# A change to a kernel

A Trainium2 kernel in Tile. Each change is traced through the code before it is run; then its result is given, and at the end why.

## The inputs

From the reference program:

~~~python
D_MODEL = 1024
BATCH = 1
SEQ = 4096
DEPTH = 1
HEAD_DIM = 64
SB_HEADS = 8
SW_HEADS = 8
SW_KV_HEADS = 2
SB_WIDTH = SB_HEADS * HEAD_DIM
SW_WIDTH = SW_HEADS * HEAD_DIM
SW_KV_WIDTH = SW_KV_HEADS * HEAD_DIM
MIX_WIDTH = SB_WIDTH + SW_WIDTH
WINDOW = 128
BLOCK = 128
RMS_EPS = 1e-6
NEG_INF = -1e30
IN_SPLIT_SIZES = (SB_WIDTH, SB_WIDTH, SB_WIDTH, SB_WIDTH, SW_WIDTH, SW_KV_WIDTH, SW_KV_WIDTH, SW_WIDTH)
IN_WIDTH = 4 * SB_WIDTH + 2 * SW_WIDTH + 2 * SW_KV_WIDTH
kernel_name = "hymba_stickbreak_swa_sink_adaln"
_drawn_inputs = setup_inputs
def setup_inputs(seed: int = 0) -> dict:
    key = jax.random.key(seed)
    ks = jax.random.split(key, 11)
    D = D_MODEL
    x = jax.random.normal(ks[0], (BATCH, SEQ, D), jnp.float32)
    c = jax.random.normal(ks[1], (BATCH, D), jnp.float32)
    w_ada = jax.random.normal(ks[2], (DEPTH, D, 3 * D), jnp.float32) * (0.5 * D ** -0.5)
    b_ada = jax.random.normal(ks[3], (DEPTH, 3 * D), jnp.float32) * 0.01
    norm_g = 1.0 + 0.01 * jax.random.normal(ks[4], (DEPTH, D), jnp.float32)
    w_in = jax.random.normal(ks[5], (DEPTH, D, IN_WIDTH), jnp.float32) * (D ** -0.5)
    sinks = jax.random.normal(ks[6], (DEPTH, SW_HEADS), jnp.float32) * 0.5
    w_out = jax.random.normal(ks[7], (DEPTH, MIX_WIDTH, D), jnp.float32) * (MIX_WIDTH ** -0.5)
    final_g = 1.0 + 0.01 * jax.random.normal(ks[8], (D,), jnp.float32)
    return {"x": x, "c": c, "w_ada": w_ada, "b_ada": b_ada, "norm_g": norm_g,
            "w_in": w_in, "sinks": sinks, "w_out": w_out, "final_g": final_g}
def setup_inputs(seed=0):
    import zlib
    import numpy as np
    out = dict(_drawn_inputs(seed))
    spreads = {}
    factors = {'b_ada': 8.0, 'norm_g': 8.0, 'sinks': 200.0, 'final_g': 200.0}
    for name, (base, spread) in spreads.items():
        noise = np.random.default_rng([zlib.crc32(name.encode()), seed]).standard_normal(out[name].shape)
        drawn = base * np.exp(spread * noise) if base else spread * noise
        out[name] = __import__('jax').numpy.asarray(drawn.astype(out[name].dtype))
    for name, factor in factors.items():
        out[name] = (out[name] * factor).astype(out[name].dtype)
    return out
~~~

## The kernel

This version passes the check below. Parts that the changes do not touch are left out, as marked.

~~~python
from contextlib import ExitStack
import concourse.bass as bass
import concourse.tile as tile
from concourse import mybir
from concourse._compat import with_exitstack
F32 = mybir.dt.float32
F16 = mybir.dt.float16
BF16 = mybir.dt.bfloat16
I32 = mybir.dt.int32
AF = mybir.ActivationFunctionType
ALU = mybir.AluOpType
PSUM = bass.MemoryType.PSUM
DRAM = bass.MemoryType.DRAM
D = 1024
KD = D // 128
NCH = 26
SBQ, SBK, SBV, SBG, SWQ, SWK, SWV, SWG = 0, 4, 8, 12, 16, 20, 21, 22
T = 512
NB = T // 128
EPS = 1e-6
HS = 16.0
WS = 1024.0
PROJ = 1.0 / (HS * WS)
# ... lines 24 to 29 stand in the diff
        self.tc, self.nc = tc, tc.nc
        self.x, self.c, self.w_ada, self.b_ada, self.norm_g = x[0], c, w_ada[0], b_ada, norm_g
        self.w_in, self.sinks, self.w_out, self.final_g, self.out = w_in[0], sinks, w_out[0], final_g, out[0]
# ... lines 33 to 35 left out
    def open_const(self, ctx):
# ... lines 37 to 39 left out
        d = ctx.enter_context(tc.tile_pool(name="dram", bufs=1, space=DRAM))
        self.wsc = [d.tile([128, KD, 2, 128], F16, name=f"wsc{i}") for i in range(NCH)]
# ... lines 42 to 48 stand in the diff
        self.s16 = p.tile([128, KD], F32, name="s16")
        self.sink = p.tile([128, 8], F32, name="sink")
        self.nsink = p.tile([128, 8], F32, name="nsink")
        self.mh = p.tile([128, 1], F32, name="mh")
        self.alive = p.tile([128, 4], F32, name="alive")
# ... lines 54 to 60 stand in the diff
    def mm(self):
        return self.P["mm"].tile([128, 512], F32, tag="mm", name="mm")
    def setup_small(self):
        nc = self.nc
        P = self.P
# ... lines 66 to 70 left out
        nc.gpsimd.affine_select(out=self.ident, in_=self.ident, pattern=[[-1, 128]],
                                compare_op=ALU.not_equal, fill=1.0, base=0, channel_multiplier=1)
        nc.vector.memset(self.mh, -0.5)
        nc.vector.memset(self.alive, 0.0)
        ps = self.mm()
        nc.tensor.transpose(ps[:, 0:40], rows[:, :], self.ident[0:40, 0:40])
        col = self.const.tile([128, 40], F32, name="col")
        nc.vector.tensor_copy(col, ps[:, 0:40])
        cond = self.const.tile([128, KD], F32, name="cond")
# ... lines 80 to 106 stand in the diff
        nc.vector.tensor_scalar(out=self.nsink, in0=self.sink, scalar1=-1.0, scalar2=None, op0=ALU.mult)
# ... lines 108 to 119 stand in the diff
                                fill=0.0, base=-128, channel_multiplier=-1)
# ... lines 121 to 143 stand in the diff
        nc.sync.dma_start(out=st, in_=self.w_in[:, c * 128:(c + 1) * 128].rearrange("(k p) n -> p k n", p=128))
        nc.scalar.activation(dst[:, :, 0, :], st, AF.Copy, scale=WS)
        nc.vector.scalar_tensor_tensor(out=dst[:, :, 1, :], in0=st, scalar=WS, in1=dst[:, :, 0, :],
                                       op0=ALU.mult, op1=ALU.subtract)
        nc.sync.dma_start(out=self.wsc[c][:], in_=dst)
    def w_prefetch(self, s, c):
        nc = self.nc
        t = self.P["w"].tile([128, KD, 2, 128], F16, tag="w", name="w")
        if self.wfirst and s == 0:
            self.split_chunk(c, t)
# ... lines 154 to 159 stand in the diff
        self.split_chunk(SWV, self.wv[:, :, :, 512:640])
    def rinv(self, ssq):
        nc = self.nc
        r = self.P["sm"].tile([128, 1], F32, tag="r", name="r")
# ... lines 164 to 189 stand in the diff
            for j in range(2):
                for i in range(2):
                    kk = k + j
                    nc.tensor.transpose(ps[:, j * 256 + i * 128: j * 256 + (i + 1) * 128],
                                        st[2 * g + i][:, kk * 128:(kk + 1) * 128], self.ident)
            h = self.P["h32"].tile([128, 2, 256], F32, tag="h32", name="h32")
            for j in range(2):
                kk = k + j
                nc.scalar.activation(h[:, j, :], ps[:, j * 256:(j + 1) * 256], AF.Identity,
                                     bias=self.s16[:, kk:kk + 1], scale=self.a16[:, kk:kk + 1])
# ... lines 200 to 210 stand in the diff
        items = []
        def part(k0):
            if k0 == 0:
                st["ps"] = self.mm()
                self.advance_w()
            w, hT, ps = self.wq[(s, c)], self.hT[s], st["ps"]
            for k in range(k0, k0 + 2):
                for i, (a, b) in enumerate(PASSES):
                    nc.tensor.matmul(out=ps, lhsT=w[:, k, a, :], rhs=hT[:, k, b, :],
                                     start=(k == 0 and i == 0), stop=(k == KD - 1 and i == 2))
            if k0 == KD - 2:
                evac(ps)
                del self.wq[(s, c)]
# ... lines 224 to 292 stand in the diff
        P = self.P
        sw = pair >= 4
        kkey = (s, 4) if sw else (s, pair)
        kt, q = self.k[kkey], self.q[(s, pair)]
        kp = self.kp[4 if sw else pair]
        z = P["z"].tile([128, 4, 256], F32, tag="z", name="z")
        for h in range(2):
# ... lines 300 to 319 stand in the diff
            nc.scalar.activation(nb, z, AF.Sigmoid, scale=-0.125)
            nc.scalar.activation(be, z, AF.Sigmoid, scale=0.125)
            nc.gpsimd.affine_select(out=be[:, :, 128:256], in_=be[:, :, 128:256], pattern=[[0, 4], [-1, 128]],
                                    compare_op=ALU.is_ge, fill=0.0, base=-1, channel_multiplier=1)
            d1 = self.d1.rearrange("p u n -> p (u n)")[:, ::-1]
            nbf = nb.rearrange("p u n -> p (u n)")[:, ::-1]
            nc.vector.tensor_tensor_scan(out=nbf, data0=nbf, data1=d1, initial=1.0, op0=ALU.mult, op1=ALU.max)
            if self.general:
                nc.vector.tensor_copy(self.carry[:, 2 * g:2 * g + 2, 2 * pair:2 * pair + 2].rearrange("p i h -> p h i"),
                                      nb[:, :, 0].rearrange("p (h i) -> p h i", i=2))
# ... lines 330 to 336 stand in the diff
            nm = P["sm"].tile([128, 4], F32, tag="nm", name="nm")
            sm = P["sm"].tile([128, 4], F32, tag="smm", name="smm")
            es = P["sm"].tile([128, 4], F32, tag="es", name="es")
            h0 = (pair - 4) * 2
            first = (s == 0 and g == 0 and not self.general)
            for u in range(4):
# ... lines 343 to 350 stand in the diff
                if c0:
                    nc.gpsimd.memset(p[:, u, 0:128], 0.0)
                nc.scalar.activation(p[:, u, c0:256], sp[:, u, c0:256], AF.Exp, scale=-1.0, bias=nm[:, u:u + 1],
                                     accum_out=sm[:, u:u + 1])
# ... lines 355 to 357 left out
            nc.scalar.activation(es, es, AF.Exp)
            nc.vector.tensor_tensor(out=sm, in0=sm, in1=es, op=ALU.add)
            nc.vector.reciprocal(sm, sm)
# ... lines 361 to 383 stand in the diff
            v = self.v[vb]
            for i, (a, e) in enumerate(PASSES):
# ... lines 386 to 390 left out
        cols = slice(g * 256, (g + 1) * 256)
# ... lines 392 to 395 left out
    def gate(self, s, pair, g, pv):
        nc = self.nc
        if g == 0:
            self.yT[(s, pair)] = self.P["yT"].tile([128, 2, T], F16, tag="yT", name="yT")
        y = self.yT[(s, pair)]
        cols = slice(g * 256, (g + 1) * 256)
        y32 = self.P["y32"].tile([128, 256], F32, tag="y32", name="y32")
        nc.vector.tensor_tensor(out=y32, in0=pv, in1=self.g[(s, pair)][:, cols], op=ALU.mult)
        nc.vector.tensor_copy(y[:, 0, cols], y32)
        nc.gpsimd.tensor_tensor(out=y[:, 1, cols], in0=y32, in1=y[:, 0, cols], op=ALU.subtract)
    def o_items(self, s, tb, row0):
        nc = self.nc
        st = {}
        items = []
        rows = bass.ds(row0 + tb * 128, 128)
        def part(n, m0):
            if n == 0 and m0 == 0:
                st["x"] = self.f32t()
                nc.sync.dma_start(out=st["x"], in_=self.x[rows, :])
            if m0 == 0:
                st["ps"] = self.mm()
            ps = st["ps"]
            for m in range(m0, m0 + 2):
                y = self.yT[(s, m)]
                for i, (a, b) in enumerate(PASSES):
                    nc.tensor.matmul(out=ps, lhsT=y[:, a, tb * 128:(tb + 1) * 128],
                                     rhs=self.wo[:, m, b, n * 512:(n + 1) * 512],
                                     start=(m == 0 and i == 0), stop=(m == 7 and i == 2))
            if m0 == 6:
                xt = st["x"]
                sl = slice(n * 512, (n + 1) * 512)
# ... lines 427 to 436 stand in the diff
            for m0 in range(0, 8, 2):
                items.append((1300.0, lambda n=n, m0=m0: part(n, m0)))
        return items
    def advance_w(self):
        if self.wpos < len(self.worder):
            s, c = self.worder[self.wpos]
            self.wpos += 1
            self.w_prefetch(s, c)
    def main(self):
# ... lines 446 to 471 stand in the diff
        self.groups = []
        def add(items, after=-1):
            for ns, f in items:
                fill.append((ns, f, after))
        def pair_groups(s, pair):
            for g in range(2):
                self.groups.append((len(fill), s, pair, g))
# ... lines 479 to 547 stand in the diff
            while done_s3[0] < after or (t < nt and due[t] <= start[i] and ready(t, i)):
                run_tick(t)
# ... lines 550 to 554 left out
    def reach_flag(self):
        nc = self.nc
        m = self.P["sm"].tile([128, 1], F32, tag="ssq", name="am")
        nc.vector.tensor_reduce(out=m, in_=self.alive, op=ALU.max, axis=mybir.AxisListType.X)
        ps = self.mm()
        nc.tensor.transpose(ps[0:1, 0:128], m, self.ident)
        nc.vector.tensor_reduce(out=m[0:1], in_=ps[0:1, 0:128], op=ALU.max, axis=mybir.AxisListType.X)
        self.flag = self.const.tile([1, 1], I32, name="flag")
        nc.vector.tensor_scalar(out=self.flag, in0=m[0:1], scalar1=0.0, scalar2=None, op0=ALU.is_gt)
# ... lines 564 to 579 stand in the diff
            d1 = P["d1"].tile([128, 4, 129], F32, tag="d1", name="d1o")
            zz = z[:, 4 * e:4 * e + 4, :]
            cr = self.carry[:, qb, 4 * e:4 * e + 4]
# ... lines 583 to 586 left out
            nc.scalar.activation(be, zz, AF.Sigmoid, scale=0.125)
            nbf = nb.rearrange("p u n -> p (u n)")[:, ::-1]
            d1f = d1.rearrange("p u n -> p (u n)")[:, ::-1]
# ... lines 590 to 600 stand in the diff
                for h in range(2):
# ... lines 602 to 605 left out
        nc.vector.tensor_tensor(out=acc, in0=pv, in1=acc, op=ALU.add)
    def run_general(self, ctx):
# ... lines 608 to 634 stand in the diff
        with tc.For_i(0, NS, 1) as s:
            self.hT, self.q, self.k, self.g, self.v, self.yT, self.wq = {}, {}, {}, {}, {}, {}, {}
            self.worder, self.wpos = [], 0
            row0 = s * T
            def chunk(c, evac):
                self.w_prefetch("G", c)
                run(self.chunk_items("G", c, evac))
            def attend(pair):
# ... lines 643 to 653 stand in the diff
            chunk(SWK, self.evac_k("G", 4, "ksw"))
# ... lines 655 to 658 left out
            for p in range(4):
                chunk(SBK + p, self.evac_k("G", p, "ksb"))
# ... lines 661 to 669 stand in the diff
            with tc.For_i(0, s * NB + 2, 1) as jj:
                for qb in range(NB):
                    idx = nc.s_assert_within(s * NB - jj + (qb + 1), 0, NS * NB + 2,
                                             skip_runtime_bounds_check_because="jj is at most s * NB + 1")
                    self.older(qb, idx)
            for p in range(4):
                for g in range(2):
                    self.gate("G", p, g, self.acc[:, p, g * 256:(g + 1) * 256])
            for tb in range(NB):
# ... lines 679 to 689 stand in the diff
        kn.open_work(wctx, "", BUFS)
# ... lines 691 to 700 stand in the diff
    import concourse.bacc as _bacc
# ... lines 702 to 704 left out
    for name in _INS:
        a = _np.ascontiguousarray(inputs[name])
        arrays[f"in_{name}_dram"] = a
        args.append(nc.dram_tensor(f"in_{name}_dram", a.shape, mybir.dt.from_np(a.dtype), kind="ExternalInput").ap())
    args.append(nc.dram_tensor("out_0_dram", tuple(inputs["x"].shape), F32, kind="ExternalOutput").ap())
# ... lines 710 to 713 left out
~~~

## The check

Each version is built for the chip and then run in the instruction-level simulator with its race detector on. The run must end, and the outputs must be finite and agree with the reference within bounds. A version can fail by a data race, a semaphore race, a deadlock, NaN or inf, wrong values, a read of memory that it has not written, or a refusal by the build. The simulator fills memory that was never written with NaN and refuses most reads of bytes that still belong to an earlier tile. Tile gives a tile its slot at its first write; tiles of one tag take their slots in the order in which the code first writes them, while other ready work may be reordered; a deadlock over slots is found when the kernel is built.

## Change 1, to the kernel above

~~~diff
--- before.py
+++ after.py
@@ -24,6 +24,7 @@
 YS = 1.0 / 16.0
 OUTS = 1.0 / (YS * WS)
 NEG = -1e30
+TICK = 5200.0
 PASSES = ((0, 0), (0, 1), (1, 0))
 class Kern:
     def __init__(self, tc, x, c, w_ada, b_ada, norm_g, w_in, sinks, w_out, final_g, out):
@@ -42,7 +43,7 @@
         self.ident = p.tile([128, 128], F32, name="ident")
         self.wo = p.tile([128, KD, 2, D], F16, name="wo")
         self.wv = p.tile([128, KD, 2, 640], F16, name="wv")
-        self.bias = p.tile([128, 8, 256], BF16, name="bias")
+        self.bias = p.tile([128, 256], BF16, name="bias")
         self.d1 = p.tile([128, 4, 256], BF16, name="d1")
         self.fg = p.tile([128, D], F32, name="fg")
         self.a16 = p.tile([128, KD], F32, name="a16")
@@ -54,7 +55,7 @@
     def open_work(self, ctx, sfx, bufs):
         self.P = {}
         for nm, n in bufs.items():
-            kw = dict(space=PSUM) if nm in ("mm", "z", "wt", "pv") else {}
+            kw = dict(space=PSUM) if nm in ("mm", "z", "pv") else {}
             self.P[nm] = ctx.enter_context(self.tc.tile_pool(name=nm + sfx, bufs=n, **kw))
     def f32t(self):
         return self.P["f"].tile([128, D], F32, tag="f", name="f")
@@ -80,27 +81,53 @@
         nc.scalar.activation(cond, col[:, 0:8], AF.Sigmoid)
         nc.vector.tensor_tensor(out=cond, in0=cond, in1=col[:, 0:8], op=ALU.mult)
         self.col, self.cond = col, cond
-    def setup_mod(self, which):
-        nc = self.nc
+    def mod_load(self, which, j, st):
+        c0 = which * D + j * 128
+        self.nc.sync.dma_start(out=st, in_=self.w_ada[:, c0:c0 + 128].rearrange("(k p) n -> p k n", p=128))
+    def mod_mm(self, ps, j, st):
+        for k in range(KD):
+            self.nc.tensor.matmul(out=ps[:, j:j + 1], lhsT=st[:, k, :], rhs=self.cond[:, k:k + 1],
+                                  start=(k == 0), stop=(k == KD - 1))
+    def mod_add(self, which, ps):
         mod = self.const.tile([128, KD], F32, name=f"mod{which}")
+        o = 16 + which * KD
+        self.nc.vector.tensor_tensor(out=mod, in0=ps[:, 0:KD], in1=self.col[:, o:o + KD], op=ALU.add)
+        return mod
+    def setup_x0(self):
+        nc = self.nc
+        stage = self.wo.rearrange("p m e n -> p m (e n)").bitcast(F32).rearrange("p m (k n) -> p m k n", n=128)
+        xs = [self.x_load(self.x[b * 128:(b + 1) * 128, :]) for b in range(2)]
+        for j in range(KD):
+            self.mod_load(1, j, stage[:, j])
+        xs += [self.x_load(self.x[b * 128:(b + 1) * 128, :]) for b in range(2, NB)]
+        xT = self.P["hT"].tile([128, KD, T], F32, tag="hT", name="xT")
+        for t in xs:
+            self.x_norm(t)
+        for k in range(KD):
+            ps = self.mm()
+            for b in range(NB):
+                nc.tensor.transpose(ps[:, b * 128:(b + 1) * 128], xs[b][:, k * 128:(k + 1) * 128], self.ident)
+            nc.vector.tensor_copy(xT[:, k, :], ps)
         ps = self.P["pv"].tile([128, 512], F32, tag="pv", name="modps")
         for j in range(KD):
-            st = self.f32t().rearrange("p (k n) -> p k n", n=128)
-            c0 = which * D + j * 128
-            nc.sync.dma_start(out=st, in_=self.w_ada[:, c0:c0 + 128].rearrange("(k p) n -> p k n", p=128))
-            for k in range(KD):
-                nc.tensor.matmul(out=ps[:, j:j + 1], lhsT=st[:, k, :], rhs=self.cond[:, k:k + 1],
-                                 start=(k == 0), stop=(k == KD - 1))
-        o = 16 + which * KD
-        nc.vector.tensor_tensor(out=mod, in0=ps[:, 0:KD], in1=self.col[:, o:o + KD], op=ALU.add)
-        return mod
-    def setup_ah(self):
-        nc = self.nc
-        scale = self.setup_mod(1)
+            self.mod_mm(ps, j, stage[:, j])
+        scale = self.mod_add(1, ps)
         nc.vector.tensor_scalar(out=self.a16, in0=scale, scalar1=1.0, scalar2=HS, op0=ALU.add, op1=ALU.mult)
         nc.vector.tensor_tensor(out=self.a16, in0=self.a16, in1=self.col[:, 8:16], op=ALU.mult)
-        shift = self.setup_mod(0)
+        for j in range(KD):
+            self.mod_load(0, j, stage[:, j])
+        ps = self.P["pv"].tile([128, 512], F32, tag="pv", name="modps")
+        for j in range(KD):
+            self.mod_mm(ps, j, stage[:, j])
+        shift = self.mod_add(0, ps)
         nc.vector.tensor_scalar(out=self.s16, in0=shift, scalar1=HS, scalar2=None, op0=ALU.mult)
+        self.advance_w()
+        hT = self.hT[0] = self.P["hT"].tile([128, KD, 2, T], F16, tag="hT", name="hT")
+        for k in range(KD):
+            nc.scalar.activation(xT[:, k, :], xT[:, k, :], AF.Identity, bias=self.s16[:, k:k + 1],
+                                 scale=self.a16[:, k:k + 1])
+            nc.vector.tensor_copy(hT[:, k, 0, :], xT[:, k, :])
+            nc.vector.tensor_tensor(out=hT[:, k, 1, :], in0=xT[:, k, :], in1=hT[:, k, 0, :], op=ALU.subtract)
     def setup_masks(self):
         nc = self.nc
         nc.sync.dma_start(out=self.sink, in_=self.sinks.to_broadcast([128, 8]))
@@ -108,12 +135,10 @@
         rel = self.P["y32"].tile([128, 256], F32, tag="y32", name="rel")
         nc.gpsimd.iota(rel, pattern=[[-1, 256]], base=128, channel_multiplier=1,
                        allow_small_or_imprecise_dtypes=True)
-        for h in range(8):
-            nc.vector.tensor_scalar(out=self.bias[:, h, :], in0=rel, scalar1=-8.0 * 2.0 ** -(h + 1), scalar2=None,
-                                    op0=ALU.mult)
-        nc.gpsimd.affine_select(out=self.bias, in_=self.bias, pattern=[[0, 8], [-1, 256]], compare_op=ALU.is_ge,
+        nc.vector.tensor_scalar(out=self.bias, in0=rel, scalar1=-1.0, scalar2=None, op0=ALU.mult)
+        nc.gpsimd.affine_select(out=self.bias, in_=self.bias, pattern=[[-1, 256]], compare_op=ALU.is_ge,
                                 fill=NEG, base=128, channel_multiplier=1)
-        nc.gpsimd.affine_select(out=self.bias, in_=self.bias, pattern=[[0, 8], [1, 256]], compare_op=ALU.is_ge,
+        nc.gpsimd.affine_select(out=self.bias, in_=self.bias, pattern=[[1, 256]], compare_op=ALU.is_ge,
                                 fill=NEG, base=-1, channel_multiplier=-1)
         nc.gpsimd.memset(self.d1, 1.0)
         nc.gpsimd.affine_select(out=self.d1, in_=self.d1, pattern=[[0, 4], [1, 256]], compare_op=ALU.is_ge,
@@ -121,23 +146,41 @@
     def setup_wo_items(self):
         nc = self.nc
         st = {}
-        def gate():
-            gate = self.setup_mod(2)
-            gb = self.f32t()
-            for k in range(KD):
-                gc = self.P["h32"].tile([128, 128], F32, tag="h32", name="gc")
-                nc.vector.tensor_copy(gc, gate[:, k:k + 1].to_broadcast([128, 128]))
-                ps = self.P["pv"].tile([128, 512], F32, tag="pv", name="gps")
-                nc.tensor.matmul(out=ps[:, 0:128], lhsT=gc, rhs=self.ident, start=True, stop=True)
-                nc.vector.tensor_copy(gb[:, k * 128:(k + 1) * 128], ps[:, 0:128])
-            st["gb"] = gb
-        def wo(m):
-            t = self.f32t()
-            nc.sync.dma_start(out=t, in_=self.w_out[m * 128:(m + 1) * 128, :])
+        def view(t):
+            return t.rearrange("p (k n) -> p k n", n=128)
+        def load(i):
+            if i >= 2 * KD:
+                return
+            t = st[i] = self.f32t()
+            if i < KD:
+                self.mod_load(2, i, view(t))
+            else:
+                nc.sync.dma_start(out=t, in_=self.w_out[(i - KD) * 128:(i - KD + 1) * 128, :])
+        def gates(i):
+            if i == 0:
+                st["ps"] = self.P["pv"].tile([128, 512], F32, tag="pv", name="modps")
+            self.mod_mm(st["ps"], i, view(st.pop(i)))
+            if i == KD - 1:
+                gate = self.mod_add(2, st["ps"])
+                gb = st["gb"] = self.fg
+                for k in range(KD):
+                    gc = self.P["y32"].tile([128, 128], F32, tag="y32", name="gc")
+                    nc.vector.tensor_copy(gc, gate[:, k:k + 1].to_broadcast([128, 128]))
+                    ps = self.P["pv"].tile([128, 512], F32, tag="pv", name="gps")
+                    nc.tensor.matmul(out=ps[:, 0:128], lhsT=gc, rhs=self.ident, start=True, stop=True)
+                    nc.vector.tensor_copy(gb[:, k * 128:(k + 1) * 128], ps[:, 0:128])
+        def wo(i):
+            t = st.pop(i)
+            m = i - KD
             nc.vector.scalar_tensor_tensor(out=t, in0=t, scalar=WS, in1=st["gb"], op0=ALU.mult, op1=ALU.mult)
             nc.scalar.activation(self.wo[:, m, 0, :], t, AF.Copy)
             nc.vector.tensor_tensor(out=self.wo[:, m, 1, :], in0=t, in1=self.wo[:, m, 0, :], op=ALU.subtract)
-        return [(0.0, gate)] + [(0.0, lambda m=m: wo(m)) for m in range(KD)]
+        def first():
+            load(0)
+        def step(i):
+            load(i + 1)
+            gates(i) if i < KD else wo(i)
+        return [(0.0, first)] + [(0.0, lambda i=i: step(i)) for i in range(2 * KD)] + [(0.0, self.load_fg)]
     def split_chunk(self, c, dst):
         nc = self.nc
         st = self.f32t().rearrange("p (k n) -> p k n", n=128)
@@ -154,6 +197,8 @@
         else:
             nc.sync.dma_start(out=t, in_=self.wsc[c][:])
         self.wq[(s, c)] = t
+    def load_fg(self):
+        self.nc.sync.dma_start(out=self.fg, in_=self.final_g.unsqueeze(0).to_broadcast([128, D]))
     def split_wv(self):
         for i in range(4):
             self.split_chunk(SBV + i, self.wv[:, :, :, i * 128:(i + 1) * 128])
@@ -164,26 +209,29 @@
         nc.gpsimd.tensor_scalar(out=r, in0=ssq, scalar1=1.0 / D, scalar2=EPS, op0=ALU.mult, op1=ALU.add)
         nc.gpsimd.tensor_tensor(out=r, in0=r, in1=self.mh, op=ALU.pow)
         return r
-    def x_norm(self, src):
-        nc = self.nc
+    def x_load(self, src):
         xt = self.f32t()
-        nc.sync.dma_start(out=xt, in_=src)
+        self.nc.sync.dma_start(out=xt, in_=src)
+        return xt
+    def ssq(self, xt):
         junk = self.P["h32"].tile([128, D], BF16, tag="h32", name="junk")
         ssq = self.P["sm"].tile([128, 1], F32, tag="ssq", name="ssq")
-        nc.scalar.activation(junk, xt, AF.Square, accum_out=ssq)
-        r = self.rinv(ssq)
-        nc.vector.tensor_scalar(out=xt, in0=xt, scalar1=r, scalar2=None, op0=ALU.mult)
-        return xt
+        self.nc.scalar.activation(junk, xt, AF.Square, accum_out=ssq)
+        return self.rinv(ssq)
+    def x_norm(self, xt):
+        r = self.ssq(xt)
+        self.nc.vector.tensor_scalar(out=xt, in0=xt, scalar1=r, scalar2=None, op0=ALU.mult)
     def x_items(self, s, row0):
         nc = self.nc
-        items = []
         st = {}
         def load(g):
             if g == 0:
                 self.hT[s] = self.P["hT"].tile([128, KD, 2, T], F16, tag="hT", name="hT")
-            for i in range(2):
-                b = 2 * g + i
-                st[b] = self.x_norm(self.x[bass.ds(row0 + b * 128, 128), :])
+            for b in (2 * g, 2 * g + 1):
+                st[b] = self.x_load(self.x[bass.ds(row0 + b * 128, 128), :])
+        def norm(g):
+            for b in (2 * g, 2 * g + 1):
+                self.x_norm(st[b])
         def tr(g, k):
             hT = self.hT[s]
             ps = self.mm()
@@ -200,11 +248,11 @@
             cols = slice(g * 256, (g + 1) * 256)
             nc.vector.tensor_copy(hT[:, k:k + 2, 0, cols], h)
             nc.gpsimd.tensor_tensor(out=hT[:, k:k + 2, 1, cols], in0=h, in1=hT[:, k:k + 2, 0, cols], op=ALU.subtract)
+        out = []
         for g in range(2):
-            items.append((0.0, lambda g=g: load(g)))
-            for k in range(0, KD, 2):
-                items.append((440.0, lambda g=g, k=k: tr(g, k)))
-        return items
+            out.append(([(0.0, lambda g=g: load(g))], [(0.0, lambda g=g: norm(g))],
+                        [(440.0, lambda g=g, k=k: tr(g, k)) for k in range(0, KD, 2)]))
+        return out
     def chunk_items(self, s, c, evac):
         nc = self.nc
         st = {}
@@ -224,69 +272,77 @@
         for k0 in range(0, KD, 2):
             items.append((1300.0, lambda k0=k0: part(k0)))
         return items
-    def split_heads(self, ps, dst):
-        nc = self.nc
-        nc.scalar.activation(dst[0:64, 0], ps[0:64], AF.Copy, scale=PROJ)
-        nc.scalar.activation(dst[64:128, 1], ps[64:128], AF.Copy, scale=PROJ)
-        nc.vector.scalar_tensor_tensor(out=dst[64:128, 0], in0=ps[0:64], scalar=PROJ, in1=dst[0:64, 0],
+    def split_heads(self, ps, dst, scale=(PROJ, PROJ)):
+        nc = self.nc
+        a, b = scale
+        nc.scalar.activation(dst[0:64, 0], ps[0:64], AF.Copy, scale=a)
+        nc.scalar.activation(dst[64:128, 1], ps[64:128], AF.Copy, scale=b)
+        nc.vector.scalar_tensor_tensor(out=dst[64:128, 0], in0=ps[0:64], scalar=a, in1=dst[0:64, 0],
                                        op0=ALU.mult, op1=ALU.subtract)
-        nc.vector.scalar_tensor_tensor(out=dst[0:64, 1], in0=ps[64:128], scalar=PROJ, in1=dst[64:128, 1],
+        nc.vector.scalar_tensor_tensor(out=dst[0:64, 1], in0=ps[64:128], scalar=b, in1=dst[64:128, 1],
                                        op0=ALU.mult, op1=ALU.subtract)
     def evac_q(self, s, pair):
         def f(ps):
-            t = self.P["q"].tile([128, 2, T], F16, tag="q", name="q")
-            self.split_heads(ps, t)
+            nc = self.nc
+            t = self.P["q"].tile([128, 2, 2, T], F16, tag="q", name="q")
+            h = 2 * (pair - 4)
+            self.split_heads(ps, t[:, 0], (PROJ, PROJ) if pair < 4 else (PROJ * 2.0 ** (h - 2), PROJ * 2.0 ** (h - 1)))
+            nc.sync.dma_start(out=t[0:64, 1], in_=t[64:128, 0])
+            nc.sync.dma_start(out=t[64:128, 1], in_=t[0:64, 0])
             self.q[(s, pair)] = t
         return f
     def evac_k(self, s, pair, pool):
         def f(ps):
-            nc = self.nc
-            t = self.P[pool].tile([128, 2, 2, T], F16, tag=pool, name=pool)
-            self.split_heads(ps, t[:, 0])
-            nc.sync.dma_start(out=t[0:64, 1], in_=t[64:128, 0])
-            nc.sync.dma_start(out=t[64:128, 1], in_=t[0:64, 0])
+            t = self.P[pool].tile([128, 2, T], F16, tag=pool, name=pool)
+            self.split_heads(ps, t)
             self.k[(s, pair)] = t
         return f
     def evac_g(self, s, pair):
         def f(ps):
             nc = self.nc
             t = self.P["gs"].tile([128, T], F32, tag="gs", name="gs")
-            if pair < 4:
-                nc.scalar.activation(t, ps, AF.Sigmoid, scale=PROJ)
-            else:
-                nc.scalar.activation(t, ps, AF.Exp, scale=-PROJ)
-                nc.vector.tensor_scalar(out=t, in0=t, scalar1=1.0, scalar2=None, op0=ALU.add)
-                nc.vector.reciprocal(t, t)
+            nc.scalar.activation(t, ps, AF.Sigmoid, scale=PROJ)
             nc.vector.scalar_tensor_tensor(out=t, in0=ps, scalar=PROJ * YS / WS, in1=t, op0=ALU.mult, op1=ALU.mult)
             self.g[(s, pair)] = t
         return f
     def v_items(self, s, blk0):
         nc = self.nc
-        items = []
         st = {}
+        def evac(ps, tb, cols):
+            if tb not in st:
+                st[tb] = self.v[blk0 + tb] = self.P["v"].tile([128, 2, 640], F16, tag="v", name="v")
+            else:
+                self.vready.add(blk0 + tb)
+            t = st[tb]
+            nc.scalar.activation(t[:, 0, cols], ps, AF.Copy, scale=PROJ)
+            nc.vector.scalar_tensor_tensor(out=t[:, 1, cols], in0=ps, scalar=PROJ, in1=t[:, 0, cols],
+                                           op0=ALU.mult, op1=ALU.subtract)
         def part(tb, k0):
             if k0 == 0:
-                st["a"], st["b"] = self.mm(), self.mm()
-            hT, a_, b_ = self.hT[s], st["a"], st["b"]
-            cols = slice(tb * 128, (tb + 1) * 128)
+                st["ps"] = self.mm()
+            hT, ps = self.hT[s], st["ps"]
             for k in range(k0, k0 + 2):
                 for i, (b, a) in enumerate(PASSES):
-                    s0, s1 = (k == 0 and i == 0), (k == KD - 1 and i == 2)
-                    nc.tensor.matmul(out=a_, lhsT=hT[:, k, b, cols], rhs=self.wv[:, k, a, 0:512], start=s0, stop=s1)
-                    nc.tensor.matmul(out=b_[:, 0:128], lhsT=hT[:, k, b, cols], rhs=self.wv[:, k, a, 512:640],
-                                     start=s0, stop=s1)
+                    nc.tensor.matmul(out=ps, lhsT=hT[:, k, b, tb * 128:(tb + 1) * 128], rhs=self.wv[:, k, a, 0:512],
+                                     start=(k == 0 and i == 0), stop=(k == KD - 1 and i == 2))
             if k0 == KD - 2:
-                t = self.P["v"].tile([128, 2, 640], F16, tag="v", name="v")
-                nc.scalar.activation(t[:, 0, 0:512], a_, AF.Copy, scale=PROJ)
-                nc.scalar.activation(t[:, 0, 512:640], b_[:, 0:128], AF.Copy, scale=PROJ)
-                nc.vector.scalar_tensor_tensor(out=t[:, 1, 0:512], in0=a_, scalar=PROJ, in1=t[:, 0, 0:512],
-                                               op0=ALU.mult, op1=ALU.subtract)
-                nc.vector.scalar_tensor_tensor(out=t[:, 1, 512:640], in0=b_[:, 0:128], scalar=PROJ,
-                                               in1=t[:, 0, 512:640], op0=ALU.mult, op1=ALU.subtract)
-                self.v[blk0 + tb] = t
+                evac(ps, tb, slice(0, 512))
+        def shared(tb):
+            hT = self.hT[s]
+            if tb == 0:
+                st["sw"] = self.mm()
+            ps = st["sw"][:, tb * 128:(tb + 1) * 128]
+            for k in range(KD):
+                for i, (b, a) in enumerate(PASSES):
+                    nc.tensor.matmul(out=ps, lhsT=hT[:, k, b, tb * 128:(tb + 1) * 128], rhs=self.wv[:, k, a, 512:640],
+                                     start=(k == 0 and i == 0), stop=(k == KD - 1 and i == 2))
+            if tb == NB - 1:
+                for b in range(NB):
+                    evac(st["sw"][:, b * 128:(b + 1) * 128], b, slice(512, 640))
+        items = []
         for tb in range(NB):
-            for k0 in range(0, KD, 2):
-                items.append((1640.0, lambda tb=tb, k0=k0: part(tb, k0)))
+            items.append([(1300.0, lambda tb=tb, k0=k0: part(tb, k0)) for k0 in range(0, KD, 2)])
+        items.append([(1350.0, lambda tb=tb: shared(tb)) for tb in range(NB)])
         return items
     def att_s1(self, s, pair, g, st):
         nc = self.nc
@@ -300,20 +356,21 @@
             kh = (pair - 4) // 2 if sw else h
             for i in range(2):
                 qb = 2 * g + i
-                lhs = q[:, h, qb * 128:(qb + 1) * 128]
+                cols = slice(qb * 128, (qb + 1) * 128)
                 o = z[:, h * 2 + i, :]
                 if qb == 0:
                     for j in range(2):
-                        nc.tensor.matmul(out=o[:, 0:128], lhsT=lhs, rhs=kp[:, j, kh, :], start=(j == 0), stop=(j == 1))
+                        nc.tensor.matmul(out=o[:, 0:128], lhsT=q[:, j, h, cols], rhs=kp[:, kh, :],
+                                         start=(j == 0), stop=(j == 1))
                     for j in range(2):
-                        nc.tensor.matmul(out=o[:, 128:256], lhsT=lhs, rhs=kt[:, j, kh, 0:128],
+                        nc.tensor.matmul(out=o[:, 128:256], lhsT=q[:, j, h, cols], rhs=kt[:, kh, 0:128],
                                          start=(j == 0), stop=(j == 1))
                 else:
                     for j in range(2):
-                        nc.tensor.matmul(out=o, lhsT=lhs, rhs=kt[:, j, kh, (qb - 1) * 128:(qb + 1) * 128],
+                        nc.tensor.matmul(out=o, lhsT=q[:, j, h, cols], rhs=kt[:, kh, (qb - 1) * 128:(qb + 1) * 128],
                                          start=(j == 0), stop=(j == 1))
         if g == 0 and (not sw or pair == 7):
-            nc.sync.dma_start(out=kp, in_=kt[:, :, :, T - 128:T])
+            nc.sync.dma_start(out=kp, in_=kt[:, :, T - 128:T])
         if not sw:
             nb = P["nb"].tile([128, 4, 256], F32, tag="nb", name="nb")
             be = P["beta"].tile([128, 4, 256], F32, tag="beta", name="beta")
@@ -330,7 +387,7 @@
             elif s * NB + 2 * g >= 2:
                 nc.vector.tensor_tensor(out=self.alive, in0=self.alive, in1=nb[:, :, 0], op=ALU.max)
             nc.vector.tensor_tensor(out=be[:, :, 0:255], in0=be[:, :, 0:255], in1=nb[:, :, 1:256], op=ALU.mult)
-            st["w"] = be
+            w = be
         else:
             sp = P["nb"].tile([128, 4, 256], F32, tag="nb", name="sp")
             p = P["beta"].tile([128, 4, 256], F32, tag="beta", name="p")
@@ -343,8 +400,8 @@
                 h = h0 + u // 2
                 c0 = 128 if (first and u % 2 == 0) else 0
                 bias = self.bias0 if (self.general and g == 0 and u % 2 == 0) else self.bias
-                nc.vector.tensor_tensor_reduce(out=sp[:, u, c0:256], in0=z[:, u, c0:256], in1=bias[:, h, c0:256],
-                                               scale=-0.125, scalar=self.nsink[:, h:h + 1], op0=ALU.add, op1=ALU.min,
+                nc.vector.tensor_tensor_reduce(out=sp[:, u, c0:256], in0=z[:, u, c0:256], in1=bias[:, c0:256],
+                                               scale=-2.0 ** -(h + 1), scalar=self.nsink[:, h:h + 1], op0=ALU.add, op1=ALU.min,
                                                accum_out=nm[:, u:u + 1])
             for u in range(4):
                 c0 = 128 if (first and u % 2 == 0) else 0
@@ -361,23 +418,21 @@
             for u in range(4):
                 nc.gpsimd.tensor_scalar(out=p[:, u, :], in0=p[:, u, :], scalar1=sm[:, u:u + 1], scalar2=1.0,
                                         op0=ALU.mult, op1=ALU.mult)
-            st["w"] = p
-    def att_s2(self, s, pair, g, st):
-        nc = self.nc
-        w = st["w"]
-        wt = self.P["wt"].tile([128, 2, 512], F32, tag="wt", name="wt")
-        for h in range(2):
-            for c in range(4):
-                nc.tensor.transpose(wt[:, h, c * 128:(c + 1) * 128],
-                                    w[:, h * 2 + c // 2, (c % 2) * 128:(c % 2 + 1) * 128], self.ident)
-        wT = self.P["wT"].tile([128, 2, 2, 512], F16, tag="wT", name="wT")
-        nc.scalar.activation(wT[:, 0], wt, AF.Copy, scale=WS)
-        nc.vector.scalar_tensor_tensor(out=wT[:, 1], in0=wt, scalar=WS, in1=wT[:, 0], op0=ALU.mult, op1=ALU.subtract)
-        st["wT"] = wT
+            w = p
+        self.split_w(w.rearrange("p u n -> p (u n)"), st)
+    def split_w(self, w, st):
+        nc = self.nc
+        t = st["w"] = self.P["w16"].tile([128, 2, D], F16, tag="w16", name="w16")
+        nc.scalar.activation(t[:, 0], w, AF.Copy, scale=WS)
+        nc.vector.scalar_tensor_tensor(out=t[:, 1], in0=w, scalar=WS, in1=t[:, 0], op0=ALU.mult, op1=ALU.subtract)
+    def att_s2(self, st):
+        wT = st["wT"] = self.P["wT"].tile([128, 2, KD, 128], F16, tag="wT", name="wT")
+        for e in range(2):
+            self.nc.sync.dma_start_transpose(out=wT[:, e], in_=st["w"][:, e, :])
     def att_s3(self, s, pair, g, st, blk0):
         nc = self.nc
         sw = pair >= 4
-        wT = st["wT"]
+        wT = st["wT"].rearrange("p e (h c) n -> p e h (c n)", h=2)
         pv = self.P["pv"].tile([128, 256], F32, tag="pv", name="pv")
         b = blk0 + 2 * g
         for n, (vb, c0, c1, o0) in enumerate(((b, 128, 384, 0), (b - 1, 0, 128, 0), (b + 1, 384, 512, 128))):
@@ -427,10 +482,7 @@
                 nc.vector.scalar_tensor_tensor(out=xt[:, sl], in0=ps, scalar=OUTS, in1=xt[:, sl],
                                                op0=ALU.mult, op1=ALU.add)
                 if n == 1:
-                    junk = self.P["h32"].tile([128, D], BF16, tag="h32", name="junk")
-                    ssq = self.P["sm"].tile([128, 1], F32, tag="ssq", name="ssq")
-                    nc.scalar.activation(junk, xt, AF.Square, accum_out=ssq)
-                    r = self.rinv(ssq)
+                    r = self.ssq(xt)
                     nc.vector.scalar_tensor_tensor(out=xt, in0=xt, scalar=r, in1=self.fg, op0=ALU.mult, op1=ALU.mult)
                     nc.sync.dma_start(out=self.out[rows, :], in_=xt)
         for n in range(2):
@@ -446,26 +498,21 @@
         nc = self.nc
         NS = self.NS
         self.hT, self.q, self.k, self.g, self.v, self.yT, self.wq = {}, {}, {}, {}, {}, {}, {}
-        self.kp = [self.P["kp"].tile([128, 2, 2, 128], F16, name=f"kp{i}") for i in range(5)]
-        swq = [(SWK, 4)]
-        order = [SWK, SWQ, SWG] + [SWQ + 1, SWG + 1, SWQ + 2, SWG + 2, SWQ + 3, SWG + 3]
+        self.kp = [self.P["kp"].tile([128, 2, 128], F16, name=f"kp{i}") for i in range(5)]
+        order = [SWK] + [SWG + p for p in range(4)] + [SWQ + p for p in range(4)]
         for p in range(4):
             order += [SBK + p, SBQ + p, SBG + p]
         self.worder = [(s, c) for s in range(NS) for c in order]
         self.wpos = 0
+        self.vready = {-1}
         self.setup_small()
-        self.setup_ah()
-        xi = self.x_items(0, 0)
-        for _, f in xi:
-            f()
         self.setup_masks()
         for i in range(5):
             nc.gpsimd.memset(self.kp[i], 0.0)
         v0 = self.P["v"].tile([128, 2, 640], F16, tag="v", name="v")
         nc.gpsimd.memset(v0, 0.0)
         self.v[-1] = v0
-        nc.sync.dma_start(out=self.fg, in_=self.final_g.unsqueeze(0).to_broadcast([128, D]))
-        self.advance_w()
+        self.setup_x0()
         self.advance_w()
         fill = []
         ticks = []
@@ -479,69 +526,77 @@
         last_group = {}
         for s in range(NS):
             add(self.chunk_items(s, SWK, self.evac_k(s, 4, "ksw")))
-            if s == 0:
-                add([(0.0, self.split_wv)])
             for p in range(4):
+                add(self.chunk_items(s, SWG + p, self.evac_g(s, 4 + p)))
+                if s == 0 and p == 1:
+                    add([(0.0, self.split_wv)])
+            vi = self.v_items(s, s * NB)
+            add(self.chunk_items(s, SWQ, self.evac_q(s, 4)))
+            pair_groups(s, 4)
+            nv = 5 if s else 3
+            vo = [0, 1, 4, 2, 3]
+            for i in vo[:nv]:
+                add(vi[i])
+            for p in range(1, 4):
                 add(self.chunk_items(s, SWQ + p, self.evac_q(s, 4 + p)))
-                add(self.chunk_items(s, SWG + p, self.evac_g(s, 4 + p)))
                 pair_groups(s, 4 + p)
-                if p == 0:
-                    add(self.v_items(s, s * NB))
-                if s > 0 and p >= 1:
+                if s > 0:
                     add(self.o_items(s - 1, p - 1, (s - 1) * T), last_group[s - 1])
+                elif p < 3:
+                    add(vi[vo[2 + p]])
             if s > 0:
                 add(self.o_items(s - 1, 3, (s - 1) * T), last_group[s - 1])
-            else:
-                add(self.setup_wo_items())
+            wo = self.setup_wo_items() if s == 0 else []
             xi = self.x_items(s + 1, (s + 1) * T) if s + 1 < NS else []
             for p in range(4):
-                add(self.chunk_items(s, SBK + p, self.evac_k(s, p, "ksb")))
-                add(self.chunk_items(s, SBQ + p, self.evac_q(s, p)))
-                add(self.chunk_items(s, SBG + p, self.evac_g(s, p)))
+                chunks = [self.chunk_items(s, SBK + p, self.evac_k(s, p, "ksb")),
+                          self.chunk_items(s, SBQ + p, self.evac_q(s, p)),
+                          self.chunk_items(s, SBG + p, self.evac_g(s, p))]
+                for j, ch in enumerate(chunks):
+                    for it in ch:
+                        add([it])
+                        if wo:
+                            add([wo.pop(0)])
+                    if xi and p in (1, 2) and j < 2:
+                        add(xi[p - 1][j])
                 pair_groups(s, p)
-                if xi:
-                    if p == 1:
-                        add(xi[:len(xi) // 2])
-                    if p == 2:
-                        add(xi[len(xi) // 2:])
+                if xi and p in (1, 2):
+                    add(xi[p - 1][2])
             last_group[s] = len(self.groups) - 1
         for tb in range(NB):
             add(self.o_items(NS - 1, tb, (NS - 1) * T), last_group[NS - 1])
         G = self.groups
         state = [dict() for _ in G]
-        nt = 2 * (len(G) + 1)
-        pos = [0]
+        nt = 2 * len(G) + 2
         done_s3 = [-1]
         def run_tick(t):
             g = t // 2
             if t % 2 == 0:
-                if g >= 1:
-                    _, s, p, gg = G[g - 1]
-                    self.att_s2(s, p, gg, state[g - 1])
                 if g < len(G):
                     _, s, p, gg = G[g]
                     self.att_s1(s, p, gg, state[g])
-            elif g >= 1:
+                return
+            if g >= 1:
                 _, s, p, gg = G[g - 1]
                 self.att_s3(s, p, gg, state[g - 1], s * NB)
                 state[g - 1] = None
                 done_s3[0] = g - 1
+            if g < len(G):
+                self.att_s2(state[g])
         def ready(t, i):
             g = t // 2
             if t % 2 == 0:
-                if g < len(G):
-                    return G[g][0] <= i
-                return True
+                return g >= len(G) or G[g][0] <= i
             if g >= 1:
                 _, s, p, gg = G[g - 1]
-                return (s * NB + 2 * gg + 1) in self.v
+                return (s * NB + 2 * gg + 1) in self.vready
             return True
         start = [0.0]
         for ns, _, _ in fill:
             start.append(start[-1] + ns)
         pr = [start[G[2 * n][0]] for n in range(len(G) // 2)]
         pr.append(pr[-1] + 16000.0)
-        due = [pr[j // 4] + (j % 4) / 4.0 * (pr[j // 4 + 1] - pr[j // 4]) for j in range(2 * len(G))]
+        due = [pr[j // 4] + (j % 4) * min(TICK, (pr[j // 4 + 1] - pr[j // 4]) / 4.0) for j in range(2 * len(G))]
         due += [pr[-1]] * (nt - len(due))
         t = 0
         for i, (ns, f, after) in enumerate(fill):
@@ -564,16 +619,16 @@
     def older(self, qb, idx):
         nc = self.nc
         P = self.P
-        kt = P["kv"].tile([128, 2, 8, 128], F16, tag="ko", name="ko")
+        kt = P["kv"].tile([128, 8, 128], F16, tag="ko", name="ko")
         vt = P["kv"].tile([128, 2, 512], F16, tag="vo", name="vo")
-        nc.sync.dma_start(out=kt, in_=self.kd[bass.ds(idx, 1)].rearrange("o p j h n -> (o p) j h n"))
+        nc.sync.dma_start(out=kt, in_=self.kd[bass.ds(idx, 1)].rearrange("o p h n -> (o p) h n"))
         nc.sync.dma_start(out=vt, in_=self.vd[bass.ds(idx, 1)].rearrange("o p j n -> (o p) j n"))
         z = P["z"].tile([128, 8, 128], F32, tag="z", name="zo")
         for h in range(8):
             for j in range(2):
-                nc.tensor.matmul(out=z[:, h, :], lhsT=self.q[("G", h // 2)][:, h % 2, qb * 128:(qb + 1) * 128],
-                                 rhs=kt[:, j, h, :], start=(j == 0), stop=(j == 1))
-        wt = P["wt"].tile([128, 8, 128], F32, tag="wt", name="wto")
+                nc.tensor.matmul(out=z[:, h, :], lhsT=self.q[("G", h // 2)][:, j, h % 2, qb * 128:(qb + 1) * 128],
+                                 rhs=kt[:, h, :], start=(j == 0), stop=(j == 1))
+        st = {"w": P["w16"].tile([128, 2, D], F16, tag="w16", name="w16o")}
         for e in range(2):
             nb = P["nb"].tile([128, 4, 129], F32, tag="nb", name="nbo")
             be = P["beta"].tile([128, 4, 128], F32, tag="beta", name="beo")
@@ -590,11 +645,11 @@
             nc.vector.tensor_tensor_scan(out=nbf, data0=nbf, data1=d1f, initial=1.0, op0=ALU.mult, op1=ALU.max)
             nc.vector.tensor_copy(cr, nb[:, :, 0])
             nc.vector.tensor_tensor(out=be, in0=be, in1=nb[:, :, 1:129], op=ALU.mult)
-            for h in range(4):
-                nc.tensor.transpose(wt[:, 4 * e + h, :], be[:, h, :], self.ident)
-        wT = P["wT"].tile([128, 2, 8, 128], F16, tag="wT", name="wTo")
-        nc.scalar.activation(wT[:, 0], wt, AF.Copy, scale=WS)
-        nc.vector.scalar_tensor_tensor(out=wT[:, 1], in0=wt, scalar=WS, in1=wT[:, 0], op0=ALU.mult, op1=ALU.subtract)
+            w, t = be.rearrange("p u n -> p (u n)"), st["w"][:, :, 512 * e:512 * e + 512]
+            nc.scalar.activation(t[:, 0], w, AF.Copy, scale=WS)
+            nc.vector.scalar_tensor_tensor(out=t[:, 1], in0=w, scalar=WS, in1=t[:, 0], op0=ALU.mult, op1=ALU.subtract)
+        self.att_s2(st)
+        wT = st["wT"]
         pv = P["pv"].tile([128, 4, 128], F32, tag="pv", name="pvo")
         for p in range(4):
             for i, (a, b) in enumerate(PASSES):
@@ -608,27 +663,27 @@
         tc, nc = self.tc, self.nc
         NS = self.NS
         self.general, self.wfirst = True, False
-        self.open_work(ctx, "g", dict(f=3, hT=1, w=2, q=4, ksb=1, ksw=1, kp=1, v=4, nb=1, beta=2, wT=1, gs=5, h32=1,
-                                      y32=1, yT=8, sm=4, d1=1, kv=1, gp=1, mm=2, z=1, wt=1, pv=2))
+        self.open_work(ctx, "g", dict(f=3, hT=1, w=2, q=4, ksb=1, ksw=1, kp=1, v=4, nb=1, beta=1, w16=1, wT=1, gs=5,
+                                      h32=1, y32=1, yT=8, sm=4, d1=1, kv=1, gp=1, mm=4, z=1, pv=2))
         dp = ctx.enter_context(tc.tile_pool(name="dramg", bufs=1, space=DRAM))
         nblk = NS * NB + 3
-        self.kd = dp.tile([nblk, 128, 2, 8, 128], F16, name="kd")
+        self.kd = dp.tile([nblk, 128, 8, 128], F16, name="kd")
         self.vd = dp.tile([nblk, 128, 2, 512], F16, name="vd")
         gp = self.P["gp"]
         self.acc = gp.tile([128, 4, T], F32, name="acc")
         self.carry = gp.tile([128, NB, 8], F32, name="carry")
-        self.bias0 = gp.tile([128, 8, 256], BF16, name="bias0")
+        self.bias0 = gp.tile([128, 256], BF16, name="bias0")
         vprev = gp.tile([128, 2, 640], F16, name="vprev")
-        self.kp = [self.P["kp"].tile([128, 2, 2, 128], F16, name=f"kpg{i}") for i in range(5)]
+        self.kp = [self.P["kp"].tile([128, 2, 128], F16, name=f"kpg{i}") for i in range(5)]
         for t in self.kp + [vprev]:
             nc.vector.memset(t, 0.0)
         nc.vector.tensor_copy(self.bias0, self.bias)
-        nc.vector.memset(self.bias0[:, :, 0:128], NEG)
-        zero = self.P["f"].tile([128, 2, 8, 128], F16, tag="f", name="zero")
+        nc.vector.memset(self.bias0[:, 0:128], NEG)
+        zero = self.P["f"].tile([128, 1024], F16, tag="f", name="zero")
         nc.vector.memset(zero, 0.0)
         for i in range(3):
-            nc.sync.dma_start(out=self.kd[i], in_=zero)
-            nc.sync.dma_start(out=self.vd[i], in_=zero[:, :, 0:4, :].rearrange("p j h n -> p j (h n)"))
+            nc.sync.dma_start(out=self.kd[i], in_=zero.rearrange("p (h n) -> p h n", n=128))
+            nc.sync.dma_start(out=self.vd[i], in_=zero.rearrange("p (j n) -> p j n", n=512))
         def run(items):
             for _, f in items:
                 f()
@@ -643,11 +698,14 @@
                 for g in range(2):
                     st = {}
                     self.att_s1("G", pair, g, st)
-                    self.att_s2("G", pair, g, st)
+                    self.att_s2(st)
                     self.att_s3("G", pair, g, st, 0)
-            run(self.x_items("G", row0))
+            for g in self.x_items("G", row0):
+                for it in g:
+                    run(it)
             self.v[-1] = vprev
-            run(self.v_items("G", 0))
+            for it in self.v_items("G", 0):
+                run(it)
             for tb in range(NB):
                 nc.sync.dma_start(out=self.vd[bass.ds(s * NB + (tb + 3), 1)].rearrange("o p j n -> (o p) j n"),
                                   in_=self.v[tb][:, :, 0:512])
@@ -661,9 +719,9 @@
                 kt = self.k[("G", p)]
                 for tb in range(NB):
                     nc.sync.dma_start(
-                        out=self.kd[bass.ds(s * NB + (tb + 3), 1), :, :, 2 * p:2 * p + 2, :].rearrange(
-                            "o p j h n -> (o p) j h n"),
-                        in_=kt[:, :, :, tb * 128:(tb + 1) * 128])
+                        out=self.kd[bass.ds(s * NB + (tb + 3), 1), :, 2 * p:2 * p + 2, :].rearrange(
+                            "o p h n -> (o p) h n"),
+                        in_=kt[:, :, tb * 128:(tb + 1) * 128])
                 chunk(SBQ + p, self.evac_q("G", p))
                 chunk(SBG + p, self.evac_g("G", p))
                 attend(p)
@@ -679,11 +737,15 @@
                 run(self.o_items("G", tb, row0))
             nc.vector.tensor_copy(vprev, self.v[NB - 1])
             nc.vector.tensor_copy(self.bias0, self.bias)
-BUFS = dict(f=4, hT=2, w=3, q=2, ksb=2, ksw=1, kp=1, v=5, nb=1, beta=2, wT=1, gs=3, h32=1, y32=2, yT=12, sm=4,
-            mm=2, z=1, wt=1, pv=2)
+BUFS = dict(f=4, hT=2, w=3, q=2, ksb=2, ksw=1, kp=1, v=5, nb=1, beta=2, w16=1, wT=1, gs=5, h32=2, y32=1, yT=12, sm=2,
+            mm=4, z=1, pv=2)
+def finish(tc, kn):
+    reach = tc.nc.values_load(kn.flag[0:1, 0:1], min_val=0, max_val=1)
+    with tc.If(reach > 0):
+        with ExitStack() as gctx:
+            kn.run_general(gctx)
 @with_exitstack
 def body(ctx, tc, x, c, w_ada, b_ada, norm_g, w_in, sinks, w_out, final_g, out):
-    nc = tc.nc
     kn = Kern(tc, x, c, w_ada, b_ada, norm_g, w_in, sinks, w_out, final_g, out)
     kn.open_const(ctx)
     with ExitStack() as wctx:
@@ -691,10 +753,7 @@
         with tc.manual_schedule():
             kn.main()
             kn.reach_flag()
-    reach = nc.values_load(kn.flag[0:1, 0:1], min_val=0, max_val=1)
-    with tc.If(reach > 0):
-        with ExitStack() as gctx:
-            kn.run_general(gctx)
+    finish(tc, kn)
 _INS = ["x", "c", "w_ada", "b_ada", "norm_g", "w_in", "sinks", "w_out", "final_g"]
 def kernel(**inputs):
     import numpy as _np
~~~

### Trace

1. Hunks in order.
- `TICK`: pacing constant.
- `self.bias` shrinks to [128,256] bf16; PSUM pool "wt" goes.
- `setup_x0`: stages `w_ada` in `self.wo` by bitcast; `xT` in tag hT; tags f, mm, pv.
- `setup_masks`: one shared bias.
- `setup_wo_items`: pipelined f loads, `modps` held in pv, `gb` aliases `self.fg`, `load_fg` last.
- `x_load`, `ssq`, `x_items`: split into load, norm, transpose.
- `evac_q`/`evac_k`: the swapped copy moves to q; per-head q scales.
- `evac_g`: Sigmoid for all pairs.
- `v_items`: `shared` packs four groups into one mm bank; `vready`.
- `att_s1`: indices, scale; `split_w` (tag w16); `att_s2` uses `dma_start_transpose`.
- `main`: order, ticks, `due`.
- `older`, `run_general`: shapes, bufs.
- `BUFS`, `finish`.

2. PSUM. mm 4 banks, z [128,4,256] f32 = 4 KiB = 2 banks, pv 2 banks: 8 of 8. It fits in both paths.

3. SBUF, in KiB per partition. f 16; hT 2×16=32 (`xT` is 8×512×4 = 16); w 12; q 2×4=8; ksb 4; ksw 2; kp 5×0.5=2.5; v 5×2.5=12.5; nb 4; beta 8; w16 4; wT 4; gs 10; h32 4; y32 1; yT 24; sum 148. Constants: wo 32, wv 20, fg 4, d1 2, ident 0.5, bias 0.5, small tiles about 1: 60. Total about 208, at the limit, so bytes follow. Work: 148×1024 = 151552. Large constants: 59×1024 = 60416. Sum 211968 against about 212,800, leaving about 800 bytes. Small tiles padded to 32 bytes: a16, s16, sink, nsink, mh, alive, cond, mod0–2, flag = 352; col 160; sm 5 tags×2×32 = 320; sum 832, leaving almost nothing. `rows` is allocated in left-out lines. Old total for comparison: q 4, ksb 8, ksw 4, kp 5, gs 6, h32 2, y32 2, bias 4 = 35; new 8+4+2+2.5+10+4+1+0.5+4 (w16) = 36; sm falls by 320 bytes. Net growth is about 700 bytes. The margin is thin and cannot be settled exactly. General path: q +8, w16 +4, against ksb −2, ksw −2, kp −2.5, beta −4, ko −2, bias0 −3.5: it shrinks.

4. `setup_x0`. `stage[:, j]` is 2048 f16 = 1024 f32 = [8,128], matching `mod_load`. Four `xs` fill f=4; the old staging through f is gone, so all four fit. The shift loads overwrite `stage` after the scale matmuls read the same tile, a tracked write-after-read. `mod_mm` column j opens with `start=(k == 0)` and closes before column j+1; the Trainium skill, "PSUM — Partial Sum Buffer", states that the first flag clears bits, not data, so finished columns survive. `xT` and `hT` use both hT slots; `hT[1]` later takes the slot of `xT`, freed here. `wo(i)` overwrites `self.wo` only after these reads.

5. Does the shared bias keep the softmax? Old: sp = −0.125·(z − 8·2^-(h+1)·rel) = −z/8 + 2^-(h+1)·rel. New: −2^-(h+1)·(z' − rel) with z' = z·2^(h−2): −z/8 + 2^-(h+1)·rel. Identical. In `evac_q`, h = 2(pair−4): head h gets 2^(h−2), head h+1 gets 2^(h−1) = 2^((h+1)−2). For head 7 the factor is 32 on q of order 1 to 5, far below the f16 maximum. rel in the window is 0..127, exact in bf16. Masked entries give 1e30·2^-8, and Exp of the negative is 0.

6. Is the swap on q complete? `t[:,0]` head 0 holds [hi; lo], head 1 [lo; hi], as does k. j=0 gives qhi·khi + qlo·klo; j=1 gives qlo·khi + qhi·klo. For SW, with kh ≠ h parity, the two j terms trade places and the sum is unchanged. Both DMAs read `t[:, 0]` and write `t[:, 1]`, disjoint bytes.

7. Transposed layout. w16 `[:, e, :]` is (u, n) = 8 blocks of 128, block = 4h + 2i + half, equal to the old `h * 2 + c // 2`, `c % 2`. The rearrange `(h c)` with h=2 restores [e,h,512]. The Trainium skill, "DMA: Bandwidth & Descriptors", demands HWDGE, 2-byte dtype, an SBUF destination and one transposing stream: all issue from `nc.sync` in f16. How the builder maps a [128,1024] source onto [128,8,128] is not printed, and the Trainium skill does not say. w·1024 ≤ 1024 is finite in f16.

8. Ticks. Even t: s1(g) writes w16. Odd t: s3(g−1) reads wT, then `att_s2(state[g])` writes wT. With w16=1, s1(g+1) follows s2(g); with wT=1, s2(g) follows s3(g−1) in code order. The last tick 2·len(G)+1 runs s3(len(G)−1). No cycle.

9. Gate tiles. The four SW gates are made before `pair_groups(s, 4)`. At s≥1 start, the last pair 3 of s−1 may still hold a slot. Its groups' ticks are due at offsets 0..3×min(5200, ·) from pr, and the final s3 falls on the first odd tick of the next pair, after SWQ. So gs(s−1,3) plus four SW gates = 5 = gs. Is gs(s−1,2) free? Its last s3 falls on tick 1 of pair 3, due within 5200 ns, equal to the SWK chunk, before the first SW gate is evacuated at about 10400. Exactly five.

10. v blocks. Order 0, 1, shared, 2, 3. `shared` evacuates b=0..3: blocks 0 and 1 exist and join `vready`; 2 and 3 are created, and join when `part` evacuates. Live tiles: prev, 0..3 = 5 = v. For s≥1, is block 4s−2 released before `shared` writes 4s+3? Its last reader is s3 of (s−1, pair 3, g=1), reading b=4s−2, 4s−3, 4s−1. Correction: three old blocks stay live until that tick, which is tick 1 of pair 4, ready since 4s−1 is in `vready`, due at most 5200 ns after SWQ. vi[0] lasts 5200 and writes 4s at its fourth item: 3 old + 1 = 4. vi[1] writes at about 9100, after the tick. Then `shared` gives 4s−1..4s+3 = 5. This holds. For s=0, s3(g=1) waits for block 3 in `vready`.

11. `setup_wo_items`: 18 items over 48 chunk items, all popped. `modps` holds one pv slot across eight items; s3 tiles rotate through the other and are freed by `gate`. In `gates(7)`, `mod_add` frees `modps` before `gps`. `gc` in y32=1 is consumed at once. f: two staging tiles plus one `split_chunk` tile; `load_fg` comes at chunk item 18, in p=1 after `xi` load at item 16: st[15] is consumed at 17, so x 2 + split 1 + wo 1 = 4. `fg` is written by `gb`, read by `wo`, then reloaded before any `o_items` at s=1.

12. sm=2: `norm(g)` finishes each `r` before the next; nm, sm, es are one each per group.

13. Weighing. No printed line gives a certain fault. The open risks are the SBUF margin of under 200 bytes and the builder's handling of the transpose. The riskiest new access is the wT transpose overwriting a single slot, closed by `att_s3` preceding `self.att_s2(state[g])` in `run_tick`. The forecast is a pass.

Verdict before the run: it passes the check (chance of passing: 62 in 100).

### Result

The version passed the check.

## Why change 1 passed

A near version deadlocked:

~~~text
DeadlockException: Deadlock detected!
Tile f_1884 (needed by I-1885, InstDMACopy from kernel.py::187) is waiting for a slot of tag 'f' (without tag= or offset=, a tile's tag is its name) of pool 'f' (bufs=4); all of that tag's slots are held by f_1694, f_1872, f_1878, f_1880.
If the tiles on a line above must be live at the same time, raise bufs= for their tag or give some of them another tag.
  line 771, in kernel: with tile.TileContext(nc) as tc:
~~~

From that version to this one:

~~~diff
--- before.py
+++ after.py
@@ -163,5 +163,5 @@
             if i == KD - 1:
                 gate = self.mod_add(2, st["ps"])
-                gb = st["gb"] = self.f32t()
+                gb = st["gb"] = self.fg
                 for k in range(KD):
                     gc = self.P["y32"].tile([128, 128], F32, tag="y32", name="gc")
@@ -181,5 +181,5 @@
             load(i + 1)
             gates(i) if i < KD else wo(i)
-        return [(0.0, first)] + [(0.0, lambda i=i: step(i)) for i in range(2 * KD)]
+        return [(0.0, first)] + [(0.0, lambda i=i: step(i)) for i in range(2 * KD)] + [(0.0, self.load_fg)]
     def split_chunk(self, c, dst):
         nc = self.nc
@@ -531,6 +531,4 @@
                 if s == 0 and p == 1:
                     add([(0.0, self.split_wv)])
-            if s == 0:
-                add([(0.0, self.load_fg)])
             vi = self.v_items(s, s * NB)
             add(self.chunk_items(s, SWQ, self.evac_q(s, 4)))
~~~

The place that separates the two versions is tag 'f' (`f=4`) while the `setup_wo_items` steps are interleaved with the `SBK`, `SBQ`, `SBG` chunks at s=0. One item follows each chunk item: `step(15)`, which runs the last `wo`, comes after the 17th, but `add(xi[p - 1][j])` loads two x tiles after the 16th. At that point the two x tiles and the last `w_out` staging tile hold three slots, and the 17th item's `advance_w` calls `split_chunk`, which needs a fourth. Here `gb = st["gb"] = self.fg` keeps the gate row in a constant tile, so the fourth slot is free.

The near version has `gb = st["gb"] = self.f32t()`, live until the last `wo`, which stands after that `split_chunk`: five tiles, four slots. Its message fits: f_1884, for the InstDMACopy at line 187, which by the line numbers of the diff is the `split_chunk` load, waits on f_1694, the oldest holder and by the count above `gb`, and on f_1872, f_1878, f_1880, the last `w_out` staging tile and the two x tiles. The rule comes from the message: tiles of one tag live together cannot exceed bufs. That deadlock gives no program.

The alias needs `self.load_fg` at the end of the list: it overwrites `self.fg` after the last `wo` reads it and before any `o_items` at s=1. A reload before `gates(7)` would be overwritten by `gb` (not run). The simulator pass settles nothing about the chip.

The trace in hindsight. The forecast was right. Step 11 decided it: "x 2 + split 1 + wo 1 = 4", with `gb` in `self.fg` and the reload last. Step 13 ranked other places as riskiest. Step 3 holds on a recount of the general path: q +8 and w16 +4 against ksb, ksw, ko −2 each, kp −2.5, beta −4 and bias0 −3.5, which give −16. Step 5 is false in "q of order 1 to 5": `norm_g` is multiplied by 8 in the inputs, so q is of order 8 to 40; times 32 it still stays far below the f16 maximum, so the conclusion stands. Step 3 rested on the left-out size of `rows`, step 7 on the unprinted mapping of `dma_start_transpose`. The result settles both: the build found space, and the simulated values agreed.

To carry over. When a change interleaves setup work with the main stream in a manual schedule, count the tiles of each shared tag that are live at the densest point in code order, long-lived ones included. Where a constant tile is borrowed to save a slot, check that its reload stands after the last borrowed read and before its first own read.
